# A change to a kernel

A Trainium2 kernel in raw Bass for eight cores. Each change is traced through the code before it is run; then its result is given, and at the end why.

## The inputs

From the reference program:

~~~python
D_MODEL = 2048
BATCH = 2
SEQ = 8192
DEPTH = 1
D_MIX = D_MODEL
HEAD_DIM = 128
D_A = D_MIX // 2
D_B = D_MIX - D_A
N_HEADS_A = D_A // HEAD_DIM
CHUNK = 128
CONV_W = 3
D_FF = 5632
D_IN = 2 * D_A + 3 * D_B
LN_EPS = 1e-5
ALPHA = float((2 * DEPTH) ** 0.25)
BETA = float((8 * DEPTH) ** -0.25)
def setup_inputs(seed: int = 0) -> dict:
    key = jax.random.key(seed)
    ks = jax.random.split(key, 24)
    f32 = jnp.float32
    n = lambda k, shape, s: jax.random.normal(k, shape, f32) * s
    L = DEPTH
    return {
        "x": jax.random.normal(ks[0], (BATCH, SEQ, D_MODEL), f32),
        "ffa_gate": n(ks[1], (L, D_MODEL, D_FF), D_MODEL ** -0.5),
        "ffa_up": n(ks[2], (L, D_MODEL, D_FF), D_MODEL ** -0.5),
        "ffa_down": n(ks[3], (L, D_FF, D_MODEL), BETA * D_FF ** -0.5),
        "ln_a_g": 1.0 + n(ks[4], (L, D_MODEL), 0.01),
        "ln_a_b": n(ks[5], (L, D_MODEL), 0.01),
        "w_in": n(ks[6], (L, D_MODEL, D_IN), D_MODEL ** -0.5),
        "b_in": n(ks[7], (L, D_IN), 0.01),
        "w_s": n(ks[8], (L, N_HEADS_A, CHUNK, CHUNK), 0.5 * CHUNK ** -0.5),
        "b_s": 1.0 + n(ks[9], (L, N_HEADS_A, CHUNK), 0.01),
        "ln_v_g": 1.0 + n(ks[10], (L, D_A), 0.01),
        "ln_v_b": n(ks[11], (L, D_A), 0.01),
        "conv_w": n(ks[12], (L, CONV_W, D_B), CONV_W ** -0.5),
        "w_out": n(ks[13], (L, D_MIX, D_MODEL), BETA * D_MIX ** -0.5),
        "b_out": n(ks[14], (L, D_MODEL), 0.01),
        "ln_m_g": 1.0 + n(ks[15], (L, D_MODEL), 0.01),
        "ln_m_b": n(ks[16], (L, D_MODEL), 0.01),
        "ffc_gate": n(ks[17], (L, D_MODEL, D_FF), D_MODEL ** -0.5),
        "ffc_up": n(ks[18], (L, D_MODEL, D_FF), D_MODEL ** -0.5),
        "ffc_down": n(ks[19], (L, D_FF, D_MODEL), BETA * D_FF ** -0.5),
        "ln_c_g": 1.0 + n(ks[20], (L, D_MODEL), 0.01),
        "ln_c_b": n(ks[21], (L, D_MODEL), 0.01),
    }
~~~

## The kernel

This version passes the check below. Parts that the changes do not touch are left out, as marked.

~~~python
import numpy as np
import concourse.bass as bass
import concourse.mybir as mybir
from concourse.bass_utils import run_bass_kernel_spmd
F32 = mybir.dt.float32
BF16 = mybir.dt.bfloat16
AF = mybir.ActivationFunctionType
ALU = mybir.AluOpType
ALPHA = float(2.0 ** 0.25)
LN_EPS = 1e-5
D, F, SEQ, BATCH, NCORES = 2048, 5632, 8192, 2, 8
DA = D // 2
DB = D - DA
NH = DA // 128
NG = DB // 128
DIN = 2 * DA + 3 * DB
KD = D // 128
NTOK = BATCH * SEQ // NCORES
NP = 2
TP = NTOK // NP
HALO = 2
C0 = 8
W = C0 + TP
TWO = ((C0, 512), (C0 + 512, 512))
THREE = tuple((C0 - HALO + 342 * i, 342) for i in range(3))
assert 3 * 342 == TP + HALO
GROUPS = (2, 3, 3, 3)
FIRST = (0, 2, 5, 8)
LASTG = len(GROUPS) - 1
RING = 49152
NSEM = 6
LAG = 2
NPAIR = KD // 2
LNAT = (3, 4, 6, 7, 9, 10, 12, 13)
SKEW = (("g", 0, 0), ("u", 0, 0), ("g", 1, 0), ("g", 0, 1), ("u", 0, 1), ("g", 1, 1), ("u", 1, 0), ("u", 1, 1))
OCG = ((0, 1, 2, 3), (1, 2, 3, 0))
COLS = {}
NCC = 0
for _nm, _n in (("lnag", KD), ("lnmg", KD), ("lnab", KD), ("lnmb", KD), ("lncg", KD), ("lncb", KD), ("bout", KD),
                ("bu", NH), ("bB", NG), ("bC", NG), ("bX", NG), ("cw", 3 * NG), ("gv", NH), ("bv", NH), ("hm", 1)):
    COLS[_nm] = NCC
    NCC += _n
HID = 12 * W * 2
WORK = HID + 4 * 3 * 342 * 4
Y0, U0 = 0, 8 * TP * 2
VG0 = U0 + 4 * 512 * 4
NB0 = VG0 + 4 * 512 * 4
H0 = 16 * TP * 2
assert NB0 + 4 * 512 * 2 <= WORK and H0 + 2 * W * 4 <= WORK and 2 * 4096 >= 2 * TP * 4
def subs(P, w):
    return THREE if (P, w) == (0, "a") else TWO
class Prog:
    def __init__(self, seen):
        self.seen = seen
        self.table, self.count, self.owner = {}, {}, {}
        nc = self.nc = bass.Bass("TRN2", target_bir_lowering=False)
        dt = lambda n, s: nc.dram_tensor(n, s, F32, kind="ExternalInput")
# ... lines 58 to 67 left out
        self.outT = nc.dram_tensor("outT", [D, NTOK], F32, kind="ExternalOutput")
        sb = nc.alloc_sbuf_tensor
        self.res = sb("res", [128, KD, W], F32)
        self.act = sb("act", [128, KD, W], BF16)
        self.work = sb("work", [128, WORK // 2], BF16)
        self.ring = sb("ring", [128, RING // 2], BF16)
        self.rbsq = sb("rbsq", [128, 2, 4, 512], BF16)
        self.rs = sb("rs", [128, 512], F32)
        self.cpp = sb("cppsb", [128, NCC], F32)
        self.cpa = sb("cpasb", [128, 4 * KD], F32)
        self.k2 = sb("k2", [128, NH, 128], F32)
        self.wT = sb("wTbf", [128, NH * 128], BF16)
        self.vrow = sb("vrow", [128, DA], BF16)
        self.ones_m = sb("ones_m", [128, 128], BF16)
        self.ones_1 = sb("ones_1", [128, 128], BF16)
        self.st = sb("vstat", [128, 16, 6], F32)
        self.sm = sb("vsmall", [128, 8, 16], F32)
        self.carry = sb("carry", [128, NG, 2], F32)
        self.ps = [nc.alloc_psum_tensor(f"ps{i}", [128, 512], F32) for i in range(8)]
        flat = self.res[:].rearrange("p k n -> p (k n)")
        self.wst = flat[:, 0:NH * 128]
        self.ones_f = flat[:, 1024:1152]
        self.brow = [flat[0:1, 2048 + 1024 * i:3072 + 1024 * i] for i in range(3)]
        self.bmid = flat[0:1, 6144:6656].bitcast(BF16)
        self.blow = flat[0:1, 6656:7168].bitcast(BF16)
        sem = nc.alloc_semaphore
        self.s_acc = sem("acc_done")
        self.s_act = sem("act_done")
        self.s_dve = sem("dve_done")
        self.s_mask = sem("mask_done")
        self.s_sum = sem("pair_sums_done")
        self.s_pan = [sem(f"panel{i}_loaded") for i in range(NSEM)]
        self.s_x = {(P, si): sem(f"x{P}{si}_act_loaded") for P in range(NP) for si in range(len(subs(P, "a")))}
        self.s_xres = {(P, si): sem(f"x{P}{si}_res_loaded") for P in range(NP) for si in range(len(subs(P, "a")))}
        self.s_out = {(P, s): sem(f"out{P}{s}_stored") for P in range(NP) for s in range(2)}
        self.s_cpp = sem("cols_loaded")
        self.s_bvin = sem("bvin_loaded")
        self.s_bs = sem("bs_loaded")
        self.s_ws = sem("ws_loaded")
        self.s_vrow = sem("vrow_placed")
        self.panels = []
        self.panel_no = {}
        self.lay_panels()
        self.nbank = 0
        self.nstat = 0
        self.freed = {}
        self.bank_of = {}
        self.slot_of = {}
        self.pend = []
        self.ngroup = 0
    def mark(self, sem, *names):
        n = self.count[sem] = self.count.get(sem, 0) + 1
        for nm in names:
            assert self.owner.setdefault(nm, sem) == sem, nm
            self.table[nm] = n
        return 1
    def at(self, *name):
        return self.seen[name] if self.seen else 1
    def hid(self, k, c, n):
        return self.work[:, k * W + c:k * W + c + n]
    def wf(self, off, n):
        return self.work[:, off // 2:off // 2 + 2 * n].bitcast(F32)
    def sg(self, si, mm, n):
        return self.wf(HID + 4 * n * (4 * si + mm), n)
    def y(self, slot, c, n):
        o = Y0 // 2 + slot * TP + c - C0
        return self.work[:, o:o + n]
    def u(self, hh):
        return self.wf(U0 + 2048 * hh, 512)
    def vg(self, tc):
        return self.wf(VG0 + 2048 * tc, 512)
    def nb(self, tc):
        return self.work[:, NB0 // 2 + 512 * tc:NB0 // 2 + 512 * (tc + 1)]
    def hrow(self, g):
        return self.wf(H0 + 4 * W * (g % 2), W)
    def conv(self, g):
        flat = self.rbsq[:].rearrange("p s c n -> p (s c n)")
        return flat[:, 2 * TP * (g % 2):2 * TP * (g % 2 + 1)].bitcast(F32)
    def col(self, name, i=0):
        o = COLS[name] + i
        return self.cpp[:, o:o + 1]
# ... lines 149 to 155 left out
        before = [i for i, p in enumerate(self.panels) if p["last"] and p["lo"] < hi and lo < p["hi"]]
# ... lines 157 to 164 left out
        for P in range(NP):
# ... lines 166 to 182 left out
                    self.add_panel((P, "X", half), win[:, b + 2 * DB:b + 2 * DB + 256], KD, 256)
                    self.add_panel((P, "B", half), win[:, b:b + 256], KD, 256)
                for key, cg in ((0, 0), (1, 1), (2, 2), (3, 3), (4, 0)):
                    self.add_panel((P, "O", key), wo[:, cg * 512:(cg + 1) * 512], KD, 512)
    def x_cols(self, P, c, n):
        o = HALO + P * TP + c - C0
        return self.xT.ap()[:, o:o + n].rearrange("(k p) n -> p k n", p=128)
    def sp(self):
        sp = self.nc.sync
        sp.dma_start(out=self.cpp[:], in_=self.cpp_d.ap()).then_inc(self.s_cpp, 16)
        sp.dma_start(out=self.brow[0], in_=self.bvin_d.ap()).then_inc(self.s_bvin, 16)
        sp.dma_start(out=self.wst, in_=self.wsT_d.ap()).then_inc(self.s_ws, 16)
        sp.dma_start(out=self.k2[:].rearrange("p h t -> p (h t)"), in_=self.bs_d.ap().partition_broadcast(128)).then_inc(self.s_bs, 16)
        sp.wait_ge(self.s_dve, self.at("bias_low"))
        sp.dma_start(out=self.vrow[1:2, :], in_=self.bmid).then_inc(self.s_vrow, 16)
        sp.dma_start(out=self.vrow[2:3, :], in_=self.blow).then_inc(self.s_vrow, 16)
        sp.wait_ge(self.s_vrow, 32)
        sp.wait_ge(self.s_dve, self.at("wT"))
        sp.wait_ge(self.s_acc, self.at("rw", 1))
        for si, (c, n) in enumerate(THREE):
            sp.dma_start(out=self.res[:, :, c:c + n], in_=self.x_cols(0, c, n)).then_inc(self.s_xres[0, si], 16)
        for P in range(NP):
            for s, (c, n) in enumerate(TWO):
                for q in range(4):
                    sp.wait_ge(self.s_act, self.at("ln_out", P, "c", s, 4 * q + 3))
                    o = P * TP + c - C0
                    dst = self.outT.ap()[512 * q:512 * (q + 1), o:o + n].rearrange("(k p) n -> p k n", p=128)
                    sp.dma_start(out=dst, in_=self.res[:, 4 * q:4 * q + 4, c:c + n]).then_inc(self.s_out[P, s], 16)
                if P + 1 < NP:
                    sp.wait_ge(self.s_out[P, s], 64)
                    sp.dma_start(out=self.res[:, :, c:c + n], in_=self.x_cols(P + 1, c, n)).then_inc(self.s_xres[P + 1, s], 16)
        for s in range(2):
            sp.wait_ge(self.s_out[NP - 1, s], 64)
    def pool_x(self, P, si):
        c, n = subs(P, "a")[si]
        self.nc.gpsimd.dma_start(out=self.act[:, :, c:c + n], in_=self.x_cols(P, c, n)).then_inc(self.s_x[P, si], 16)
    def pool(self):
        pool = self.nc.gpsimd
        self.pool_x(0, 0)
        for n, p in enumerate(self.panels):
            self.pool_sums(max([self.at("panel_used", i) for i in p["before"]], default=0))
            for i in p["before"]:
                pool.wait_ge(self.s_acc, self.at("panel_used", i))
            pool.dma_start(out=p["view"], in_=p["src"].rearrange("(k p) n -> p k n", p=128)).then_inc(self.s_pan[n % NSEM], 16)
            if n == 1:
                self.pool_x(0, 1)
                self.pool_x(0, 2)
                pool.wait_ge(self.s_ws, 16)
                for h in range(NH):
                    v = self.wst[:, h * 128:(h + 1) * 128]
                    pool.affine_select(out=v, in_=v, pattern=[[1, 128]], compare_op=ALU.is_ge, fill=0.0, base=0,
                                       channel_multiplier=-1).then_inc(self.s_mask, 1)
            if p["key"][1:] == ("c", "d", LASTG, 3) and p["key"][0] + 1 < NP:
                P = p["key"][0] + 1
                pool.wait_ge(self.s_acc, self.at("up", P - 1, "c", 10, 1, 3))
                self.pool_x(P, 0)
                self.pool_x(P, 1)
        self.pool_sums(None)
    def pool_sums(self, used):
        while self.sums:
            P, w, si, q = self.sums[0]
            if used is not None and self.at(*self.made(P, w, si, 2 * q + 1)[0]) > used:
                return
            self.sums.pop(0)
            self.pool_sum(P, w, si, q)
    def made(self, P, w, si, pos):
        if w == "m":
            cc = self.out_order(si)[pos][1]
            return ("out_ps", P, si, cc), ("w_out", P, si, cc), cc
        return ("down_ps", P, w, LASTG, si, pos), ("down", P, w, LASTG, si, pos), pos
    def pool_sum(self, P, w, si, q):
        pool = self.nc.gpsimd
        c, n = subs(P, w)[si]
        ca = self.made(P, w, si, 2 * q)[2]
        slot = (self.sum_no[P, w, si, q]) % 2
        before = self.slot_before[P, w, si, q]
        if before:
            pool.wait_ge(self.s_acc, self.at("sumsq", *before))
        pool.wait_ge(self.s_dve, self.at(*self.made(P, w, si, 2 * q + 1)[1]))
        pool.tensor_tensor(out=self.rbsq[:, slot, 2, 0:n], in0=self.res[:, ca, c:c + n], in1=self.res[:, ca + 1, c:c + n],
                           op=ALU.add).then_inc(self.s_sum, self.mark("sum", ("added", P, w, si, q)))
        pool.wait_ge(self.s_act, self.at("squared", P, w, si, 2 * q + 1))
        pool.tensor_tensor(out=self.rbsq[:, slot, 3, 0:n], in0=self.rbsq[:, slot, 0, 0:n], in1=self.rbsq[:, slot, 1, 0:n],
                           op=ALU.add).then_inc(self.s_sum, self.mark("sum", ("squares_added", P, w, si, q)))
    def take_bank(self, name, sem, *evicted):
        b = self.nbank % 4
        self.nbank += 1
        before = self.freed.get(b)
        self.freed[b] = (sem,) + evicted
        self.bank_of[name] = b
        return self.ps[b], before
    def pe_panel(self, key, first):
        n = self.panel_no[key]
        if first:
            self.nc.tensor.wait_ge(self.s_pan[n % NSEM], 16 * (n // NSEM + 1))
        return n, self.panels[n]["view"]
    def pe(self):
        pe = self.nc.tensor
        pe.wait_ge(self.s_dve, self.at("ones"))
        for P in range(NP):
            self.pe_ffn(P, "a")
            self.pe_mixer(P)
            self.pe_ffn(P, "c")
        self.pe_stat(0)
    def pe_stat(self, keep=LAG):
        pe = self.nc.tensor
        while self.pend and self.pend[0][-1] + keep <= self.ngroup:
# ... lines 290 to 301 left out
            pe.matmul(self.ps[b][:, 0:n], self.ones_m[:], self.rbsq[:, slot, 2, 0:n], start=(q == 0),
                      stop=(q == NPAIR - 1)).then_inc(self.s_acc, self.mark("acc", ("sum", P, w, si, q)))
            pe.wait_ge(self.s_sum, self.at("squares_added", P, w, si, q))
            pe.matmul(self.ps[b + 1][:, 0:n], self.ones_m[:], self.rbsq[:, slot, 3, 0:n], start=(q == 0),
                      stop=(q == NPAIR - 1)).then_inc(self.s_acc, self.mark("acc", ("sumsq", P, w, si, q)))
    def pe_gate_up(self, P, w, kind, j, si):
        pe = self.nc.tensor
        c, n = subs(P, w)[si]
        pn, view = self.pe_panel((P, w, kind, j), si == 0)
        for mm in range(4):
# ... lines 312 to 322 left out
            for k in range(KD):
                if fresh and w == "c":
                    pe.wait_ge(self.s_act, self.at("ln_out", P, "m", si, k))
                i = pe.matmul(ps[:, 0:n], view[:, k, mm * 128:(mm + 1) * 128], self.act[:, k, c:c + n],
                              start=(k == 0), stop=(k == KD - 1))
            i.then_inc(self.s_acc, self.mark("acc", name, ("panel_used", pn)))
            self.pe_stat(0)
    def pe_down(self, P, w, g, cg, si):
# ... lines 331 to 334 left out
        for c4 in range(4):
# ... lines 336 to 340 left out
            for k in range(kk):
                if cc == 0:
                    pe.wait_ge(self.s_dve, self.at("hid", P, w, FIRST[g] + k // 4, si, k % 4))
                i = pe.matmul(ps[:, 0:n], view[:, k, c4 * 128:(c4 + 1) * 128], self.hid(k, c, n), start=(k == 0), stop=(k == kk - 1))
            i.then_inc(self.s_acc, self.mark("acc", name, ("panel_used", pn)))
            self.ngroup += 1
            self.pe_stat()
# ... lines 348 to 375 left out
    def pe_rowsums(self):
        pe = self.nc.tensor
        pe.wait_ge(self.s_mask, NH)
        for i in range(2):
            pe.matmul(self.ps[4 + i][:, 0:512], self.ones_f, self.wst[:, i * 512:(i + 1) * 512], start=True,
                      stop=True).then_inc(self.s_acc, self.mark("acc", ("rw", i)))
            self.freed[4 + i] = (self.s_dve, "k2", 4 * i + 3)
    def pe_mix(self, P, p, s):
        pe = self.nc.tensor
        pe.wait_ge(self.s_dve, self.at("v_norm", P, p, s, 3))
        for hh in range(4):
            h = 4 * p + hh
            pe.wait_ge(self.freed[4 + hh][0], self.at(*self.freed[4 + hh][1:]))
            for tc in range(4):
                i = pe.matmul(self.ps[4 + hh][:, tc * 128:(tc + 1) * 128], self.nb(tc)[:, hh * 128:(hh + 1) * 128],
                              self.wT[:, h * 128:(h + 1) * 128], start=True, stop=True)
            i.then_inc(self.s_acc, self.mark("acc", ("mix", P, p, s, hh)))
            self.freed[4 + hh] = (self.s_dve, "y_mix", P, p, s, hh)
    def pe_mixer(self, P):
        pe = self.nc.tensor
        last = None
        for p, s in ((0, 0), (0, 1), (1, 0), (1, 1)):
            c, n = TWO[s]
            pn, view = self.pe_panel((P, "U", p), s == 0)
            for hh in range(4):
# ... lines 401 to 404 left out
                for k in range(KD):
                    if p == 0 and hh == 0:
                        pe.wait_ge(self.s_act, self.at("ln_out", P, "a", s + 1 if P == 0 else s, k))
                    i = pe.matmul(ps[:, 0:n], view[:, k, hh * 128:(hh + 1) * 128], self.act[:, k, c:c + n],
                                  start=(k == 0), stop=(k == KD - 1))
                i.then_inc(self.s_acc, self.mark("acc", name, ("panel_used", pn)))
                self.pe_stat(0)
                if hh == 1 and last:
# ... lines 413 to 416 left out
            for tc in range(4):
# ... lines 418 to 429 left out
                pe.matmul(ps[:, 0:512], self.ones_1[:], self.vrow[:, p * 512:(p + 1) * 512], start=False,
                          stop=True).then_inc(self.s_acc, self.mark("acc", ("v_ps", P, p, s, tc), ("panel_used", pn)))
            last = (p, s)
        for half in range(4):
            for jq in range(2):
                g = 2 * half + jq
                for kind in ("C", "X"):
                    pn, view = self.pe_panel((P, kind, half), jq == 0)
                    for si, (c, n) in enumerate(subs(P, "a")):
# ... lines 439 to 445 left out
                        for k in range(KD):
                            i = pe.matmul(ps[:, 0:n], view[:, k, jq * 128:(jq + 1) * 128], self.act[:, k, c:c + n],
                                          start=(k == 0), stop=(k == KD - 1))
                        i.then_inc(self.s_acc, self.mark("acc", name, ("panel_used", pn)))
                    if last:
                        self.pe_mix(P, *last)
                        last = None
            for jq in range(2):
                g = 2 * half + jq
                pn, view = self.pe_panel((P, "B", half), jq == 0)
                for s, (c, n) in enumerate(TWO):
# ... lines 457 to 460 left out
                    for k in range(KD):
                        i = pe.matmul(ps[:, 0:n], view[:, k, jq * 128:(jq + 1) * 128], self.act[:, k, c:c + n],
                                      start=(k == 0), stop=(k == KD - 1))
                    i.then_inc(self.s_acc, self.mark("acc", name, ("panel_used", pn)))
        for s in range(2):
            for pos, cc in self.out_order(s):
                self.pe_out(P, s, pos, cc)
    def out_order(self, s):
        return [(4 * i + c4, 4 * cg + c4) for i, cg in enumerate(OCG[s]) for c4 in range(4)]
    def pe_out(self, P, s, pos, cc):
        pe = self.nc.tensor
        c, n = TWO[s]
        c4 = cc % 4
        key = 4 if s == 1 and cc < 4 else cc // 4
        pn, view = self.pe_panel((P, "O", key), c4 == 0 and (s == 0 or key == 4))
        name = ("out_ps", P, s, cc)
        ps, before = self.take_bank(name, self.s_dve, "w_out", P, s, cc)
        if before:
            pe.wait_ge(before[0], self.at(*before[1:]))
        for k in range(KD):
            if pos == 0 and k < 8:
                pe.wait_ge(self.s_dve, self.at("y_a", P, k // 4, s, k % 4))
            elif pos == 0:
                pe.wait_ge(self.s_dve, self.at("y_b", P, k - 8, s))
            i = pe.matmul(ps[:, 0:n], view[:, k, c4 * 128:(c4 + 1) * 128], self.y(k, c, n), start=(k == 0), stop=(k == KD - 1))
        i.then_inc(self.s_acc, self.mark("acc", name, ("panel_used", pn)))
        self.ngroup += 1
        self.pe_stat()
        if pos % 2:
            self.pend.append((P, "m", s, n, pos // 2, self.ngroup))
    def amark(self, *name):
        return self.mark("act", name)
    def act_(self):
        act = self.nc.scalar
        act.wait_ge(self.s_dve, self.at("cols"))
        for P in range(NP):
            self.act_ffn(P, "a", (P - 1, "c", 1) if P else None)
            self.act_mixer(P, (P, "a", len(subs(P, "a")) - 1))
            self.act_ffn(P, "c", (P, "m", 1))
        self.act_ln_head(NP - 1, "c", 1)
        for q in range(KD // 2):
            self.act_ln(NP - 1, "c", 1, q)
    def act_stat(self, P, w, si, pos, cc, *made):
        act = self.nc.scalar
        c, n = subs(P, w)[si]
        slot = self.slot_of[P, w, si, pos // 2]
        act.wait_ge(self.s_dve, self.at(*made))
        before = self.slot_before[P, w, si, pos // 2]
        if before:
            act.wait_ge(self.s_sum, self.at("squares_added", *before))
        act.activation(out=self.rbsq[:, slot, pos % 2, 0:n], in_=self.res[:, cc, c:c + n], func=AF.Square).then_inc(
            self.s_act, self.amark("squared", P, w, si, pos))
    def act_ln_head(self, P, w, si):
        act = self.nc.scalar
        c, n = subs(P, w)[si]
        b = self.bank_of["stat", P, w, si]
        act.wait_ge(self.s_acc, self.at("sum", P, w, si, NPAIR - 1))
        if self.ln_before[P, w, si]:
            act.wait_ge(self.s_dve, self.at("ln_rstd", *self.ln_before[P, w, si]))
        act.activation(out=self.rs[:, 0:n], in_=self.ps[b][:, 0:n], func=AF.Square).then_inc(self.s_act, self.amark("ln_msq", P, w, si))
        act.wait_ge(self.s_dve, self.at("ln_var", P, w, si))
        act.activation(out=self.rs[:, 0:n], in_=self.rs[:, 0:n], func=AF.Sqrt).then_inc(self.s_act, self.amark("ln_std", P, w, si))
    def act_ln(self, P, w, si, q):
        act = self.nc.scalar
        c, n = subs(P, w)[si]
        for cc in (2 * q, 2 * q + 1):
            t = self.res[:, cc, c:c + n]
            out = t if w == "c" else self.act[:, cc, c:c + n]
            act.wait_ge(self.s_dve, self.at("ln_t", P, w, si, q))
            act.activation(out=out, in_=t, func=AF.Identity, bias=self.col(f"ln{w}b", cc),
                           scale=self.col(f"ln{w}g", cc)).then_inc(self.s_act, self.amark("ln_out", P, w, si, cc))
    def act_silu(self, P, w, j, si, mm):
        act = self.nc.scalar
        n = subs(P, w)[si][1]
        act.wait_ge(self.s_acc, self.at("gate", P, w, j, si, mm))
        if j:
            act.wait_ge(self.s_dve, self.at("hid", P, w, j - 1, si, mm))
        elif w == "c":
            act.wait_ge(self.s_dve, self.at("y_b", P, NG - 1, 1))
            act.wait_ge(self.s_act, self.at("c_row", P, NG - 1, len(subs(P, "a")) - 1))
        elif P:
            act.wait_ge(self.s_dve, self.at("hid", P - 1, "c", 10, 1, 3))
        act.activation(out=self.sg(si, mm, n), in_=self.ps[self.bank_of["gate", P, w, j, si, mm]][:, 0:n],
                       func=AF.Silu).then_inc(self.s_act, self.amark("silu", P, w, j, si, mm))
    def act_silus(self, P, w, j, si):
        for mm in range(4):
            self.act_silu(P, w, j, si, mm)
    def act_ffn(self, P, w, late):
        ns = len(subs(P, w))
        for g, npair in enumerate(GROUPS):
            for j in range(FIRST[g], FIRST[g] + npair):
                if g == 0 and ns == 2:
                    continue
                for si in range(ns):
                    self.act_silus(P, w, j, si)
            if g == 0 and ns == 2:
                self.act_silu(P, w, 0, 0, 0)
                self.act_ln_head(*late)
                for mm in range(1, 4):
                    self.act_silu(P, w, 0, 0, mm)
                for q in range(KD // 2):
                    self.act_ln(*late, q)
                self.act_silus(P, w, 1, 0)
                self.act_silus(P, w, 0, 1)
                self.act_silus(P, w, 1, 1)
        for si in range(ns):
            for cc in range(KD):
                self.act_stat(P, w, si, cc, cc, "down", P, w, LASTG, si, cc)
                if si:
                    self.act_beside(P, w, si - 1, cc)
    def act_beside(self, P, w, si, pos):
        if pos == 2:
            self.act_ln_head(P, w, si)
        if pos in LNAT:
            q = LNAT.index(pos)
            if q:
                self.act_ln(P, w, si, q - 1)
        if pos == KD - 1:
            self.act_ln(P, w, si, len(LNAT) - 1)
    def act_mixer(self, P, late):
        act = self.nc.scalar
        self.act_ln_head(*late)
        before = None
        for p, s in ((0, 0), (0, 1), (1, 0), (1, 1)):
            for hh in range(4):
                act.wait_ge(self.s_acc, self.at("u_ps", P, p, s, hh))
                if before:
                    act.wait_ge(self.s_dve, self.at("y_a", P, *before, hh))
                act.activation(out=self.u(hh), in_=self.ps[self.bank_of["u_ps", P, p, s, hh]][:, 0:512], func=AF.Gelu_apprx_tanh,
                               bias=self.col("bu", 4 * p + hh)).then_inc(self.s_act, self.amark("u", P, p, s, hh))
            for tc in range(4):
                if before is None:
                    self.act_ln(*late, 2 * tc)
                    self.act_ln(*late, 2 * tc + 1)
                act.wait_ge(self.s_acc, self.at("v_ps", P, p, s, tc))
                if before:
                    act.wait_ge(self.s_dve, self.at("y_a", P, *before, tc))
                act.activation(out=self.vg(tc), in_=self.ps[self.bank_of["v_ps", P, p, s, tc]][:, 0:512],
                               func=AF.Gelu_apprx_tanh).then_inc(self.s_act, self.amark("v", P, p, s, tc))
            act.wait_ge(self.s_dve, self.at("v_var", P, p, s))
            act.activation(out=self.sm[:, 5, :], in_=self.sm[:, 4, :], func=AF.Sqrt).then_inc(self.s_act, self.amark("v_std", P, p, s))
            before = (p, s)
        for g in range(NG):
            for si, (c, n) in enumerate(subs(P, "a")):
                act.wait_ge(self.s_acc, self.at("C", P, g, si))
                if g >= 2:
                    act.wait_ge(self.s_dve, self.at("tap2", P, g - 2))
                else:
                    act.wait_ge(self.s_dve, self.at("y_a", P, 1, 1, 3))
                act.activation(out=self.hrow(g)[:, c:c + n], in_=self.ps[self.bank_of["C", P, g, si]][:, 0:n], func=AF.Identity,
                               bias=self.col("bC", g)).then_inc(self.s_act, self.amark("c_row", P, g, si))
        for s in range(2):
            for pos, cc in self.out_order(s):
                self.act_stat(P, "m", s, pos, cc, "w_out", P, s, cc)
                if s:
                    self.act_beside(P, "m", 0, pos)
    def dmark(self, *name):
        return self.mark("dve", name)
    def dve(self):
        self.dve_setup()
        for P in range(NP):
            self.dve_ffn(P, "a", (P - 1, "c", 1) if P else None)
            self.dve_mixer(P, (P, "a", len(subs(P, "a")) - 1))
            self.dve_ffn(P, "c", (P, "m", 1))
        self.dve_ln_head(NP - 1, "c", 1)
        self.dve_ln_scale(NP - 1, "c", 1)
        for q in range(KD // 2):
            self.dve_ln(NP - 1, "c", 1, q)
    def dve_setup(self):
        dve = self.nc.vector
        dve.memset(self.ones_f, 1.0).then_inc(self.s_dve, self.dmark("ones_f"))
        dve.memset(self.vrow[:], 0.0).then_inc(self.s_dve, self.dmark("vrow0"))
        dve.memset(self.ones_1[:], 1.0).then_inc(self.s_dve, self.dmark("ones_1"))
        dve.memset(self.ones_m[:], 1.0 / D).then_inc(self.s_dve, self.dmark("ones"))
        dve.wait_ge(self.s_cpp, 16)
        dve.tensor_scalar(out=self.cpa[:], in0=self.cpp[:, 0:4 * KD], scalar1=ALPHA, scalar2=None,
                          op0=ALU.mult).then_inc(self.s_dve, self.dmark("scaled"))
        dve.wait_ge(self.s_dve, self.at("scaled"))
        dve.tensor_tensor(out=self.cpa[:, 2 * KD:3 * KD], in0=self.cpa[:, 2 * KD:3 * KD],
                          in1=self.cpp[:, COLS["bout"]:COLS["bout"] + KD], op=ALU.add).then_inc(self.s_dve, self.dmark("cols"))
        b0, b1, b2 = self.brow
        dve.wait_ge(self.s_bvin, 16)
        dve.wait_ge(self.s_dve, self.at("vrow0"))
        dve.tensor_copy(out=self.vrow[0:1, :], in_=b0).then_inc(self.s_dve, self.dmark("bias_hi"))
        dve.wait_ge(self.s_dve, self.at("bias_hi"))
        dve.tensor_tensor(out=b1, in0=b0, in1=self.vrow[0:1, :], op=ALU.subtract).then_inc(self.s_dve, self.dmark("bias_r1"))
        dve.wait_ge(self.s_dve, self.at("bias_r1"))
        dve.tensor_copy(out=self.bmid, in_=b1).then_inc(self.s_dve, self.dmark("bias_mid"))
        dve.wait_ge(self.s_dve, self.at("bias_mid"))
        dve.tensor_tensor(out=b2, in0=b1, in1=self.bmid, op=ALU.subtract).then_inc(self.s_dve, self.dmark("bias_r2"))
        dve.wait_ge(self.s_dve, self.at("bias_r2"))
        dve.tensor_copy(out=self.blow, in_=b2).then_inc(self.s_dve, self.dmark("bias_low"))
        dve.wait_ge(self.s_mask, NH)
        dve.tensor_copy(out=self.wT[:], in_=self.wst).then_inc(self.s_dve, self.dmark("wT"))
    def dve_k2(self):
        dve = self.nc.vector
        dve.wait_ge(self.s_bs, 16)
        for h in range(NH):
            dve.wait_ge(self.s_acc, self.at("rw", h // 4))
            dve.scalar_tensor_tensor(out=self.k2[:, h, :], in0=self.ps[4 + h // 4][:, (h % 4) * 128:(h % 4 + 1) * 128],
                                     scalar=self.col("bv", h), in1=self.k2[:, h, :], op0=ALU.mult,
                                     op1=ALU.add).then_inc(self.s_dve, self.dmark("k2", h))
    def dve_ln_head(self, P, w, si):
        dve = self.nc.vector
        c, n = subs(P, w)[si]
        b = self.bank_of["stat", P, w, si]
        dve.wait_ge(self.s_acc, self.at("sumsq", P, w, si, NPAIR - 1))
        dve.wait_ge(self.s_act, self.at("ln_msq", P, w, si))
        dve.scalar_tensor_tensor(out=self.rs[:, 0:n], in0=self.ps[b + 1][:, 0:n], scalar=LN_EPS, in1=self.rs[:, 0:n], op0=ALU.add,
                                 op1=ALU.subtract).then_inc(self.s_dve, self.dmark("ln_var", P, w, si))
    def dve_ln_scale(self, P, w, si):
        dve = self.nc.vector
        n = subs(P, w)[si][1]
        b = self.bank_of["stat", P, w, si]
        dve.wait_ge(self.s_act, self.at("ln_std", P, w, si))
        dve.wait_ge(self.s_dve, self.at("ln_var", P, w, si))
        dve.reciprocal(out=self.ps[b + 1][:, 0:n], in_=self.rs[:, 0:n]).then_inc(self.s_dve, self.dmark("ln_rstd", P, w, si))
        dve.wait_ge(self.s_dve, self.at("ln_rstd", P, w, si))
    def dve_ln(self, P, w, si, q):
        dve = self.nc.vector
        c, n = subs(P, w)[si]
        b = self.bank_of["stat", P, w, si]
        t = self.res[:, 2 * q:2 * q + 2, c:c + n]
        mean = self.ps[b][:, 0:n].unsqueeze(1).to_broadcast([128, 2, n])
        rstd = self.ps[b + 1][:, 0:n].unsqueeze(1).to_broadcast([128, 2, n])
        dve.wait_ge(self.s_act, self.at("squared", P, w, si, KD - 1))
        dve.wait_ge(self.s_sum, self.at("squares_added", P, w, si, NPAIR - 1))
        dve.tensor_tensor(out=t, in0=t, in1=mean, op=ALU.subtract).then_inc(self.s_dve, self.dmark("ln_cen", P, w, si, q))
        dve.wait_ge(self.s_dve, self.at("ln_cen", P, w, si, q))
        dve.tensor_tensor(out=t, in0=t, in1=rstd, op=ALU.mult).then_inc(self.s_dve, self.dmark("ln_t", P, w, si, q))
    def dve_beside(self, P, w, si, pos):
        if pos == 2:
            self.dve_ln_head(P, w, si)
        if pos == LNAT[0]:
            self.dve_ln_scale(P, w, si)
        if pos in LNAT:
            self.dve_ln(P, w, si, LNAT.index(pos))
    def dve_hid(self, P, w, j, si, mm):
        dve = self.nc.vector
        c, n = subs(P, w)[si]
        g = max(i for i in range(len(GROUPS)) if FIRST[i] <= j)
        k = 4 * (j - FIRST[g]) + mm
        dve.wait_ge(self.s_act, self.at("silu", P, w, j, si, mm))
        dve.wait_ge(self.s_acc, self.at("up", P, w, j, si, mm))
        dve.scalar_tensor_tensor(out=self.hid(k, c, n), in0=self.sg(si, mm, n), scalar=0.5,
                                 in1=self.ps[self.bank_of["up", P, w, j, si, mm]][:, 0:n], op0=ALU.mult,
                                 op1=ALU.mult).then_inc(self.s_dve, self.dmark("hid", P, w, j, si, mm))
    def dve_down(self, P, w, g, si, cc):
        dve = self.nc.vector
        c, n = subs(P, w)[si]
        t = self.res[:, cc, c:c + n]
        ps = self.ps[self.bank_of["down_ps", P, w, g, si, cc]][:, 0:n]
        dve.wait_ge(self.s_acc, self.at("down_ps", P, w, g, si, cc))
        if g:
            dve.wait_ge(self.s_dve, self.at("down", P, w, g - 1, si, cc))
            if w == "c" and g == 1:
                dve.scalar_tensor_tensor(out=t, in0=ps, scalar=self.cpa[:, 3 * KD + cc:3 * KD + cc + 1], in1=t, op0=ALU.add,
                                         op1=ALU.add).then_inc(self.s_dve, self.dmark("down", P, w, g, si, cc))
# ... lines 719 to 724 left out
        else:
            dve.wait_ge(self.s_act, self.at("ln_out", P, "m", si, cc))
            dve.wait_ge(self.s_dve, self.at("ln_t", P, "m", si, cc // 2))
            dve.scalar_tensor_tensor(out=t, in0=t, scalar=self.cpa[:, KD + cc:KD + cc + 1], in1=ps, op0=ALU.mult,
                                     op1=ALU.add).then_inc(self.s_dve, self.dmark("down", P, w, g, si, cc))
    def dve_hids(self, P, w, j, si):
        for mm in range(4):
            self.dve_hid(P, w, j, si, mm)
    def dve_ffn(self, P, w, late):
        ns = len(subs(P, w))
        for g, npair in enumerate(GROUPS):
            for j in range(FIRST[g], FIRST[g] + npair):
                if g == 0 and ns == 2:
                    continue
                for si in range(ns):
                    self.dve_hids(P, w, j, si)
                if (P, w, j) == (0, "a", 0):
                    self.dve_k2()
            if g == 0 and ns == 2:
                self.dve_ln_head(*late)
                self.dve_ln_scale(*late)
                for q in range(2):
                    self.dve_ln(*late, q)
                for mm in range(4):
                    self.dve_ln(*late, 2 + mm)
                    self.dve_hid(P, w, 0, 0, mm)
                for q in range(6, KD // 2):
                    self.dve_ln(*late, q)
                self.dve_hids(P, w, 0, 1)
                self.dve_hids(P, w, 1, 0)
                self.dve_hids(P, w, 1, 1)
            if g != LASTG:
                for cg in range(4):
                    for si in range(ns):
                        for c4 in range(4):
                            self.dve_down(P, w, g, si, 4 * cg + c4)
                continue
            for si in range(ns):
                for cc in range(KD):
                    self.dve_down(P, w, g, si, cc)
                    if si:
                        self.dve_beside(P, w, si - 1, cc)
    def dve_mixer(self, P, late):
# ... lines 768 to 775 left out
        for half in range(4):
            for g in (2 * half, 2 * half + 1):
                self.dve_conv(P, g)
            for g in (2 * half, 2 * half + 1):
                for s, (c, n) in enumerate(TWO):
                    dve.wait_ge(self.s_acc, self.at("B", P, g, s))
                    dve.wait_ge(self.s_dve, self.at("tap2", P, g))
                    dve.scalar_tensor_tensor(out=self.y(8 + g, c, n), in0=self.ps[self.bank_of["B", P, g, s]][:, 0:n],
                                             scalar=self.col("bB", g), in1=self.conv(g)[:, c - C0:c - C0 + n], op0=ALU.add,
                                             op1=ALU.mult).then_inc(self.s_dve, self.dmark("y_b", P, g, s))
                self.dve_residual(P, 2 * g)
                self.dve_residual(P, 2 * g + 1)
# ... lines 788 to 792 left out
    def dve_residual(self, P, cc):
        dve = self.nc.vector
        t = self.res[:, cc, C0:W]
        li = len(subs(P, "a")) - 1
        dve.wait_ge(self.s_act, self.at("ln_out", P, "a", li, cc))
        dve.wait_ge(self.s_dve, self.at("ln_t", P, "a", li, cc // 2))
        dve.tensor_scalar(out=t, in0=t, scalar1=self.cpa[:, cc:cc + 1], scalar2=self.cpa[:, 2 * KD + cc:2 * KD + cc + 1], op0=ALU.mult,
                          op1=ALU.add).then_inc(self.s_dve, self.dmark("residual", P, cc))
    def dve_vnorm(self, P, p, s):
# ... lines 802 to 804 left out
        for tc in range(4):
            dve.wait_ge(self.s_act, self.at("v", P, p, s, tc))
            for hh in range(4):
                dve.bn_stats(out=st[:, 4 * tc + hh, :], in_=self.vg(tc)[:, hh * 128:(hh + 1) * 128]).then_inc(
                    self.s_dve, self.dmark("v_bn", P, p, s, tc, hh))
        dve.wait_ge(self.s_dve, self.at("v_bn", P, p, s, 3, 3))
        dve.tensor_tensor(out=sm[:, 0, :], in0=st[:, :, 1], in1=st[:, :, 4], op=ALU.add).then_inc(self.s_dve, self.dmark("v_sum", *key))
        dve.tensor_tensor(out=sm[:, 1, :], in0=st[:, :, 1], in1=st[:, :, 4], op=ALU.subtract).then_inc(self.s_dve, self.dmark("v_dif", *key))
        dve.tensor_tensor(out=sm[:, 2, :], in0=st[:, :, 2], in1=st[:, :, 5], op=ALU.add).then_inc(self.s_dve, self.dmark("v_sq", *key))
        dve.wait_ge(self.s_dve, self.at("v_dif", *key))
        dve.tensor_tensor(out=sm[:, 3, :], in0=sm[:, 1, :], in1=sm[:, 1, :], op=ALU.mult).then_inc(self.s_dve, self.dmark("v_dif2", *key))
        dve.wait_ge(self.s_dve, self.at("v_sq", *key))
        dve.tensor_scalar(out=sm[:, 2, :], in0=sm[:, 2, :], scalar1=1.0 / 128, scalar2=LN_EPS, op0=ALU.mult,
                          op1=ALU.add).then_inc(self.s_dve, self.dmark("v_within", *key))
        dve.tensor_scalar(out=sm[:, 0, :], in0=sm[:, 0, :], scalar1=0.5, scalar2=None,
                          op0=ALU.mult).then_inc(self.s_dve, self.dmark("v_mean", *key))
        dve.wait_ge(self.s_dve, self.at("v_within", *key))
        dve.scalar_tensor_tensor(out=sm[:, 4, :], in0=sm[:, 3, :], scalar=0.25, in1=sm[:, 2, :], op0=ALU.mult,
                                 op1=ALU.add).then_inc(self.s_dve, self.dmark("v_var", *key))
        dve.wait_ge(self.s_act, self.at("v_std", *key))
        dve.reciprocal(out=sm[:, 6, :], in_=sm[:, 5, :]).then_inc(self.s_dve, self.dmark("v_rstd", *key))
        dve.wait_ge(self.s_dve, self.at("v_rstd", *key))
        for tc in range(4):
            for hh in range(4):
                i = 4 * tc + hh
                hs = slice(hh * 128, (hh + 1) * 128)
                dve.tensor_scalar(out=self.nb(tc)[:, hs], in0=self.vg(tc)[:, hs], scalar1=sm[:, 0, i:i + 1], scalar2=sm[:, 6, i:i + 1],
                                  op0=ALU.subtract, op1=ALU.mult).then_inc(self.s_dve, self.dmark("v_norm", P, p, s, tc))
    def dve_ya(self, P, p, s):
        dve = self.nc.vector
        c, n = TWO[s]
        for hh in range(4):
# ... lines 837 to 839 left out
            m3 = self.ps[4 + hh][:, 0:512].rearrange("p (c t) -> p c t", c=4)
            dve.wait_ge(self.s_acc, self.at("mix", P, p, s, hh))
            if hh == 0:
                dve.wait_ge(self.s_dve, self.at("v_norm", P, p, s, 3))
# ... lines 844 to 846 left out
            dve.wait_ge(self.s_dve, self.at("y_mix", P, p, s, hh))
            dve.wait_ge(self.s_act, self.at("u", P, p, s, hh))
            dve.tensor_tensor(out=self.y(h, c, n), in0=self.vg(hh), in1=self.u(hh), op=ALU.mult).then_inc(
                self.s_dve, self.dmark("y_a", P, p, s, hh))
    def dve_conv(self, P, g):
# ... lines 852 to 854 left out
        if P:
            dve.wait_ge(self.s_dve, self.at("tap2", P, g - 2) if g >= 2 else self.at("y_a", P, 1, 1, 3))
            dve.tensor_copy(out=hr[:, C0 - 2:C0], in_=self.carry[:, g, :]).then_inc(self.s_dve, self.dmark("h_head", P, g))
        for si, (c, n) in enumerate(cs):
            dve.wait_ge(self.s_acc, self.at("X", P, g, si))
            dve.wait_ge(self.s_act, self.at("c_row", P, g, si))
            dve.scalar_tensor_tensor(out=hr[:, c:c + n], in0=self.ps[self.bank_of["X", P, g, si]][:, 0:n], scalar=self.col("bX", g),
                                     in1=hr[:, c:c + n], op0=ALU.add, op1=ALU.mult).then_inc(self.s_dve, self.dmark("h_prod", P, g, si))
        if P == 0:
            dve.wait_ge(self.s_dve, self.at("h_prod", P, g, 0))
            dve.tensor_scalar(out=hr[:, C0 - 2:C0], in0=hr[:, C0 - 2:C0], scalar1=self.col("hm"), scalar2=None,
                              op0=ALU.mult).then_inc(self.s_dve, self.dmark("h_head", P, g))
        dve.wait_ge(self.s_dve, self.at("h_head", P, g))
        dve.wait_ge(self.s_dve, self.at("h_prod", P, g, len(cs) - 1))
        if P == 0:
            dve.tensor_copy(out=self.carry[:, g, :], in_=hr[:, W - 2:W]).then_inc(self.s_dve, self.dmark("carry", g))
        if g >= 2:
            dve.wait_ge(self.s_dve, self.at("y_b", P, g - 2, 1))
        dve.tensor_scalar(out=cv, in0=hr[:, C0 - 2:W - 2], scalar1=self.col("cw", g), scalar2=None,
                          op0=ALU.mult).then_inc(self.s_dve, self.dmark("tap0", P, g))
        dve.wait_ge(self.s_dve, self.at("tap0", P, g))
        dve.scalar_tensor_tensor(out=cv, in0=hr[:, C0 - 1:W - 1], scalar=self.col("cw", NG + g), in1=cv, op0=ALU.mult,
# ... lines 877 to 880 left out
    def dve_out(self, P, s, cc):
        dve = self.nc.vector
        c, n = TWO[s]
        t = self.res[:, cc, c:c + n]
        dve.wait_ge(self.s_acc, self.at("out_ps", P, s, cc))
        dve.wait_ge(self.s_dve, self.at("residual", P, cc))
        dve.tensor_tensor(out=t, in0=self.ps[self.bank_of["out_ps", P, s, cc]][:, 0:n], in1=t,
                          op=ALU.add).then_inc(self.s_dve, self.dmark("w_out", P, s, cc))
    def note_order(self):
        order = [(P, w, si) for P in range(NP) for w in ("a", "m", "c") for si in range(len(subs(P, w)))]
        self.ln_before = dict(zip(order, [None] + order[:-1]))
        seq = [o + (q,) for o in order for q in range(NPAIR)]
        self.slot_before = {q: seq[i - 2] if i >= 2 else None for i, q in enumerate(seq)}
        self.sums = list(seq)
        self.sum_no = {q: i for i, q in enumerate(seq)}
    def write(self):
        self.note_order()
        self.sp()
        self.pool()
        self.pe()
        self.act_()
        self.dve()
        return self
def build():
    counted = Prog(None).write()
    return Prog(counted.table).write().nc
# ... lines 907 to 932 left out
def kernel(**inputs):
    nc = build()
    in_maps = [host_inputs(inputs, core) for core in range(NCORES)]
    res = run_bass_kernel_spmd(nc, in_maps, core_ids=list(range(NCORES)))
    out = np.empty((BATCH * SEQ, D), np.float32)
    for core in range(NCORES):
        out[core * NTOK:(core + 1) * NTOK] = res.results[core]["outT"].T
    return out.reshape(BATCH, SEQ, D)
~~~

## The check

Each version is built for the chip and then run in the instruction-level simulator with its race detector on. The run must end, and the outputs must be finite and agree with the reference within bounds. A version can fail by a data race, a semaphore race, a deadlock, NaN or inf, wrong values, a read of memory that it has not written, or a refusal by the build. The simulator fills memory that was never written with NaN and refuses most reads of bytes that still belong to an earlier tile. The race detector takes semaphore waits and drains, with what follows from them, as order. Queue order serves between TensorE's matmuls and transposes, except in the row-tile case below; on another engine it does not order a compute instruction's write after an earlier compute instruction's read, whatever the distance. It also counts as data races, when nothing orders them, two engines on one PSUM bank and 32-partition quadrant, reads included; two matmuls from different row tiles of one tiling mode into one bank and quadrant; and two Pool instructions in which different Q7 cores both read or both write the same 16 partitions, the cores being counted from each operand's start partition. A wait on an engine's compute instruction covers its earlier compute instructions. Most reads of SBUF or PSUM bytes last written under another tensor's name are refused, padding included.

## Change 1, to the kernel above

~~~diff
--- before.py
+++ after.py
@@ -30,6 +30,7 @@
 RING = 49152
 NSEM = 6
 LAG = 2
+POOLQ = (5, 6, 7)
 NPAIR = KD // 2
 LNAT = (3, 4, 6, 7, 9, 10, 12, 13)
 SKEW = (("g", 0, 0), ("u", 0, 0), ("g", 1, 0), ("g", 0, 1), ("u", 0, 1), ("g", 1, 1), ("u", 1, 0), ("u", 1, 1))
@@ -96,6 +97,9 @@
         self.s_dve = sem("dve_done")
         self.s_mask = sem("mask_done")
         self.s_sum = sem("pair_sums_done")
+        self.s_tail = sem("last_chunks_normalised")
+        stat = self.rbsq[:].rearrange("p s c n -> p (s c n)")
+        self.tail = [stat[:, 1024 * i:1024 * (i + 1)].bitcast(F32) for i in range(2)]
         self.s_pan = [sem(f"panel{i}_loaded") for i in range(NSEM)]
         self.s_x = {(P, si): sem(f"x{P}{si}_act_loaded") for P in range(NP) for si in range(len(subs(P, "a")))}
         self.s_xres = {(P, si): sem(f"x{P}{si}_res_loaded") for P in range(NP) for si in range(len(subs(P, "a")))}
@@ -238,6 +242,19 @@
                 self.pool_x(P, 0)
                 self.pool_x(P, 1)
         self.pool_sums(None)
+        self.pool_tail()
+    def pool_tail(self):
+        pool = self.nc.gpsimd
+        c, n = TWO[1]
+        pool.wait_ge(self.s_act, self.at("tail_scale"))
+        for q in POOLQ:
+            for cc in (2 * q, 2 * q + 1):
+                t = self.res[:, cc, c:c + n]
+                pool.tensor_tensor(out=t, in0=t, in1=self.tail[0], op=ALU.subtract).then_inc(
+                    self.s_tail, self.mark("tail", ("tail_cen", cc)))
+                pool.wait_ge(self.s_tail, self.at("tail_cen", cc))
+                pool.tensor_tensor(out=t, in0=t, in1=self.tail[1], op=ALU.mult).then_inc(
+                    self.s_tail, self.mark("tail", ("tail_t", cc)))
     def pool_sums(self, used):
         while self.sums:
             P, w, si, q = self.sums[0]
@@ -497,9 +514,22 @@
             self.act_ffn(P, "a", (P - 1, "c", 1) if P else None)
             self.act_mixer(P, (P, "a", len(subs(P, "a")) - 1))
             self.act_ffn(P, "c", (P, "m", 1))
-        self.act_ln_head(NP - 1, "c", 1)
-        for q in range(KD // 2):
-            self.act_ln(NP - 1, "c", 1, q)
+        self.act_tail()
+    def act_tail(self):
+        act = self.nc.scalar
+        P, w, si = NP - 1, "c", 1
+        b = self.bank_of["stat", P, w, si]
+        act.wait_ge(self.s_acc, self.at("sumsq", P, w, si, NPAIR - 1))
+        self.act_ln_head(P, w, si)
+        act.activation(out=self.tail[0], in_=self.ps[b][:, 0:512], func=AF.Copy).then_inc(self.s_act, self.amark("tail_mean"))
+        act.wait_ge(self.s_dve, self.at("ln_rstd", P, w, si))
+        act.activation(out=self.tail[1], in_=self.ps[b + 1][:, 0:512], func=AF.Copy).then_inc(self.s_act, self.amark("tail_scale"))
+        own = [q for q in range(KD // 2) if q not in POOLQ]
+        for i, q in enumerate(own):
+            self.act_ln(P, w, si, q)
+            if i < len(POOLQ) and i >= 1:
+                self.act_ln(P, w, si, POOLQ[i - 1])
+        self.act_ln(P, w, si, POOLQ[-1])
     def act_stat(self, P, w, si, pos, cc, *made):
         act = self.nc.scalar
         c, n = subs(P, w)[si]
@@ -526,7 +556,10 @@
         for cc in (2 * q, 2 * q + 1):
             t = self.res[:, cc, c:c + n]
             out = t if w == "c" else self.act[:, cc, c:c + n]
-            act.wait_ge(self.s_dve, self.at("ln_t", P, w, si, q))
+            if (P, w, si) == (NP - 1, "c", 1) and q in POOLQ:
+                act.wait_ge(self.s_tail, self.at("tail_t", cc))
+            else:
+                act.wait_ge(self.s_dve, self.at("ln_t", P, w, si, q))
             act.activation(out=out, in_=t, func=AF.Identity, bias=self.col(f"ln{w}b", cc),
                            scale=self.col(f"ln{w}g", cc)).then_inc(self.s_act, self.amark("ln_out", P, w, si, cc))
     def act_silu(self, P, w, j, si, mm):
@@ -624,7 +657,7 @@
             self.dve_ffn(P, "c", (P, "m", 1))
         self.dve_ln_head(NP - 1, "c", 1)
         self.dve_ln_scale(NP - 1, "c", 1)
-        for q in range(KD // 2):
+        for q in range(KD // 2 - len(POOLQ)):
             self.dve_ln(NP - 1, "c", 1, q)
     def dve_setup(self):
         dve = self.nc.vector
@@ -685,8 +718,13 @@
         rstd = self.ps[b + 1][:, 0:n].unsqueeze(1).to_broadcast([128, 2, n])
         dve.wait_ge(self.s_act, self.at("squared", P, w, si, KD - 1))
         dve.wait_ge(self.s_sum, self.at("squares_added", P, w, si, NPAIR - 1))
+        tail = (P, w, si) == (NP - 1, "c", 1)
+        if tail:
+            dve.wait_ge(self.s_act, self.at("tail_mean"))
         dve.tensor_tensor(out=t, in0=t, in1=mean, op=ALU.subtract).then_inc(self.s_dve, self.dmark("ln_cen", P, w, si, q))
         dve.wait_ge(self.s_dve, self.at("ln_cen", P, w, si, q))
+        if tail:
+            dve.wait_ge(self.s_act, self.at("tail_scale"))
         dve.tensor_tensor(out=t, in0=t, in1=rstd, op=ALU.mult).then_inc(self.s_dve, self.dmark("ln_t", P, w, si, q))
     def dve_beside(self, P, w, si, pos):
         if pos == 2:
~~~

### Trace

1. The hunks, in the diff's order.
   - `POOLQ = (5, 6, 7)`: pair indices, meaning chunks 10 to 15.
   - `__init__`: adds semaphore `s_tail`, and two fp32 views `tail[0]`, `tail[1]` of `rbsq`.
   - `pool_tail`: Pool subtracts the mean and multiplies by rstd in `res`, chunks 10 to 15, columns 520 to 1031.
   - `act_tail`: the ACT head, two PSUM copies into the `tail` views, then `act_ln` in a new pair order.
   - `act_ln`: waits on `s_tail` for the Pool pairs.
   - `dve`: the last loop runs 5 pairs instead of 8.
   - `dve_ln`: two extra waits on `s_act` for the last block.
   - Not in the diff: `sp()`, which stores the output.

2. Are the views legal and in bounds? `rbsq` is [128, 2, 4, 512] bf16, so 4096 elements per partition. `tail[0]` takes elements 0 to 1023 (slot 0, planes 0 and 1) and `tail[1]` takes 1024 to 2047 (slot 0, planes 2 and 3). Each is 512 fp32. The bytes stay under the name `rbsq`, and no new SBUF is allocated.

3. Are earlier users of slot 0 finished when ACT overwrites it? The blocks are 3+2+2 and 2+2+2, thirteen in all, with 8 pairs each, so sums are numbered 0 to 103. The last pair (103) is in slot 1 and pair 102 is in slot 0. `act_tail` begins with `act.wait_ge(self.s_acc, self.at("sumsq", P, w, si, NPAIR - 1))`. That matmul follows PE's wait for `squares_added` of pair 103, and a wait covers the earlier compute instructions of that engine. The Pool reads of planes 0 and 1, its writes of planes 2 and 3, the PE reads and the old ACT squares are therefore all behind this wait. The conv views of the same bytes belong to the mixer, before those sums. Ordered.

4. Do ACT and DVE meet on a statistics bank? Mean is in `ps[b]`, the other in `ps[b + 1]`; each is a whole 2 KiB bank. The Trainium skill's PSUM page counts two engines on one bank and quadrant as a collision, reads included.
   - ACT reads bank b for `ln_msq` and `tail_mean`. DVE first reads it in `ln_cen`, after its new wait for `tail_mean`.
   - DVE reads b+1 for `ln_var` and writes it for `ln_rstd`. ACT reads it only after `act.wait_ge(self.s_dve, self.at("ln_rstd", P, w, si))`.
   - DVE's first `ln_t` read of b+1 waits for `tail_scale`.
   - `ln_cen` on bank b beside `tail_scale` on b+1 are different banks.
   PE has ended its sums for both. No collision.

5. Is the Pool work legal and ordered? Operands are `res` and `rbsq` views in SBUF, fp32, 512 columns, all partitions starting at 0. No PSUM is touched. The first wait is on `tail_scale`, which covers `tail_mean`, ACT's squares of `res`, and through step 3 Pool's own earlier reads of `res` in `pool_sum`. DVE's last `down` writes are covered by the `s_dve` waits in `pool_sum`. For chunk 10, `tail_cen` takes `s_tail` to 1 and Pool waits for 1 before the multiply takes it to 2; chunk 15 ends at 12. Only Pool raises `s_tail`. The DVE loop now ends at pair 4 (chunks 8 and 9), so no chunk is written by both engines.

6. Can these waits form a cycle? Pool runs `pool_sums(None)` before `pool_tail`, so every sum PE needs is emitted first. ACT's copies need PE and DVE's `ln_rstd`; that needs `ln_std`, emitted earlier by ACT in `act_ln_head`. DVE pair 0 waits for the two copies, which precede every `act_ln`. No cycle.

7. In which order does ACT emit the affine now? `own = [0, 1, 2, 3, 4]`.
   - i=0: pair 0.
   - i=1: pair 1, then `POOLQ[0]` = 5.
   - i=2: pair 2, then `POOLQ[1]` = 6.
   - i=3: pair 3, as `i < len(POOLQ)` is false.
   - i=4: pair 4.
   - After the loop: pair 7.
   The order of pairs is 0, 1, 5, 2, 6, 3, 4, 7. With N the value of `s_act` before the first of them, the `ln_out` marks are: chunks 0 to 3 at N+1 to N+4; 10, 11 at N+5, N+6; 4, 5 at N+7, N+8; 12, 13 at N+9, N+10; 6, 7 at N+11, N+12; 8, 9 at N+13, N+14; 14, 15 at N+15, N+16. Each chunk waits for its own producer: `tail_t` for 10 to 15, `ln_t` for the rest.

8. Does the store still wait for all four chunks it reads? `sp()` has `sp.wait_ge(self.s_act, self.at("ln_out", P, "c", s, 4 * q + 3))` and reads `self.res[:, 4 * q:4 * q + 4, c:c + n]`. For P=1, s=1:
   - q=0 waits for chunk 3, N+4, and reads 0 to 3, finished by N+4. Closed.
   - q=1 waits for chunk 7, N+12, and reads 4 to 7, finished by N+12. Closed.
   - q=2 waits for chunk 11, which is N+6. SP has already passed N+12, so this wait adds nothing. It reads chunks 8 to 11, and chunks 8 and 9 are finished only at N+13 and N+14.
   - q=3 waits for N+16. Closed.
   The q=2 wait was enough when marks rose with the chunk number; here the last chunk of the group is marked before two of its members.

9. Could another edge order the q=2 store after chunks 8 and 9? SP has no wait between the q=1 store and this one other than that on `s_act`; it does not wait for `s_dve` or `s_tail` there. N+12 says nothing of ACT's next two instructions. ACT writes `res` chunks 8 and 9 in place, since `out = t if w == "c"`, and the DMA reads those same columns with nothing between. DVE's `ln_cen` and `ln_t` of pair 4 write the same bytes and also have no edge to this DMA. In time too, the DMA is released at N+12 while two activations of 512 elements are still to run.

10. The other stores, P=0 and s=0, use the untouched orders `act_beside` and `act_ffn`, where pairs go up by one, so their waits cover their groups. The left-out parts of `__init__` and `pe_stat` do not bear on the store.

11. Weighing: the views, banks, Pool chain and waits hold. The missing order is between ACT's `ln_out` for chunks 8 and 9 of the last half and the SP store of chunks 8 to 11. It exists on every schedule, because the count waited for is lower than the counts of two chunks read. Stale output values could follow, but the race detector should report the unordered write and DMA read first. A data race is expected.

Verdict before the run: it fails with a data race (chance of passing: 3 in 100).

### Result

The version failed with a data race.

~~~text
RaceCondition: Single-core race (core 0)
READ(res) without proper synchronization with prior op WRITE(res) which is Activation instruction #949, but this READ is only synchronized with Activation instructions through #948. The current op is SDMA packets on HWDGE queue of SP (qSPDynamicHW) engines 0,1,2,3,4,5,6,7,8,9,10,11,12,13,14,15 (#25 on engine 0).
Prior Instruction I-29516 : ACT Activation out=[dt.float32@res_set+8776:[[16512, 128], [1, 512]]] in=[dt.float32@res_set+8776:[[16512, 128], [1, 512]], dt.float32@cppsb_set+88:[[185, 128], [1, 1]], dt.float32@cppsb_set+72:[[185, 128], [1, 1]], 0] func=ActivationFunctionType.Identity  update:S[act_done]++1
Current Instruction I-89 :  SP DMACopy out=[dt.float32@outT_set+2098688:[[2048, 128], [262144, 4], [1, 512]]] in=[dt.float32@res_set+8776:[[16512, 128], [1032, 4], [1, 512]]] queue=qSPDynamicHW mode=Copy oob_is_err=True cce_op=AluOpType.bypass single_packet=False ant_dge_precooked=True  update:S[out11_stored]+=16
Prior Instruction Traceback:
  File
~~~

## Trying a fix

Step 8 found it: offset 8776 is 8 * 1032 + 520, chunk 8 at column 520; ACT #949 is its N+13 and #948 is N+12, left by the q=1 wait. Queue entry #25 is the q=2 store. Its wait must take the latest of four marks. The traceback is cut.

~~~diff
--- before.py
+++ after.py
@@ -209,5 +209,5 @@
             for s, (c, n) in enumerate(TWO):
                 for q in range(4):
-                    sp.wait_ge(self.s_act, self.at("ln_out", P, "c", s, 4 * q + 3))
+                    sp.wait_ge(self.s_act, max(self.at("ln_out", P, "c", s, cc) for cc in range(4 * q, 4 * q + 4)))
                     o = P * TP + c - C0
                     dst = self.outT.ap()[512 * q:512 * (q + 1), o:o + n].rearrange("(k p) n -> p k n", p=128)
~~~

For the last half the q=2 wait rises from N+6 to N+14, the mark of chunk 9, so all four chunks are behind it; q=0, 1 and 3 keep N+4, N+12 and N+16. Other halves keep their counts. No ACT instruction there waits for these stores, so no cycle arises. What remains is a fault in the Pool tail that the first race hid; steps 3 to 6 argue against one. Chance of passing: 93 in 100.

The patched version passed the check.

The run confirms that one wait for the highest of the four `ln_out` marks closes the race, and no second fault showed behind it; the patched version was not run on a chip. It cures the fault: for q=2 the count is exactly what the read needs, and the other stores keep theirs. No part of the change is given up. The emission order in `act_tail` was another place to mend, by putting pair 5 after pair 4.

## Why change 1 failed

The deciding rule is in the code: a wait for a count covers only instructions up to that mark, so, where no other edge orders the rest, a single count guards a group only when it is at least the highest of the group's marks. In the passing kernel pairs ran 0 to 7, and the last chunk's mark covered the three before it.

A chip would be exposed too: the Trainium skill's overview says engines run unsynchronized except through semaphores, so the store could send values before the affine.

The trace in hindsight. The forecast before the first run was right, and steps 7 and 8 decided it. The marks can be checked against the message: recounting every marked ACT instruction before the last block's affine gives N = 936. The failing run stopped at chunk 8, so it alone did not confirm the Pool chain through chunk 15; the patched version, which differs only in the SP wait, passed the check with all of it in place. No step that carried the verdict rested on left-out lines.

To carry over. When a change reorders the producers that raise one counting semaphore, recompute the mark of every member of each group a consumer reads, and check that the count it waits for, there or in an earlier wait of its own, is at least the highest of them, or that another edge orders the members above it. Include consumers the diff does not touch.
